# A change to a kernel

A Trainium2 kernel in raw Bass for eight cores. Each change is traced through the code before it is run; then its result is given, and at the end why.

## The inputs

From the reference program:

~~~python
D_MODEL = 2048
BATCH = 4
SEQ = 2048
DEPTH = 1
CHUNK = 64
HG_HEADS = 8
HG_DK = 128
HG_DV = 128
HG_WIDTH = HG_HEADS * HG_DV
AT_HEADS = 16
AT_DH = 64
AT_WIDTH = AT_HEADS * AT_DH
LEFT_CHUNKS = 8
BAND = (LEFT_CHUNKS + 1) * CHUNK
REL_CLIP = 256
N_REL = 2 * REL_CLIP + 1
D_FF = 4 * D_MODEL
N_BRANCH = 2
EPS = 1e-6
D_IN = 4 * HG_WIDTH + 3 * AT_WIDTH + N_BRANCH * D_MODEL
SPLIT_POINTS = (HG_WIDTH, 2 * HG_WIDTH, 3 * HG_WIDTH, 4 * HG_WIDTH,
                4 * HG_WIDTH + AT_WIDTH, 4 * HG_WIDTH + 2 * AT_WIDTH, 4 * HG_WIDTH + 3 * AT_WIDTH)
def setup_inputs(seed: int = 0) -> dict:
    key = jax.random.key(seed)
    ks = jax.random.split(key, 13)
    f32 = jnp.float32
    x = jax.random.normal(ks[0], (BATCH, SEQ, D_MODEL), f32)
    w_in = jax.random.normal(ks[1], (DEPTH, D_MODEL, D_IN), f32) * D_MODEL ** -0.5
    lb_logits = jax.random.normal(ks[2], (DEPTH + 1, HG_WIDTH), f32)
    hg_norm_w = 1.0 + 0.02 * jax.random.normal(ks[3], (DEPTH, HG_DV), f32)
    rel_bias = 0.1 * jax.random.normal(ks[4], (DEPTH, AT_HEADS, N_REL), f32)
    w_branch_a = jax.random.normal(ks[5], (DEPTH, HG_WIDTH, D_MODEL), f32) * HG_WIDTH ** -0.5
    w_branch_b = jax.random.normal(ks[6], (DEPTH, AT_WIDTH, D_MODEL), f32) * AT_WIDTH ** -0.5
    w_out = jax.random.normal(ks[7], (DEPTH, D_MODEL, D_MODEL), f32) * D_MODEL ** -0.5
    norm_mix_w = 1.0 + 0.02 * jax.random.normal(ks[8], (DEPTH, D_MODEL), f32)
    norm_mlp_w = 1.0 + 0.02 * jax.random.normal(ks[9], (DEPTH, D_MODEL), f32)
    w_up = jax.random.normal(ks[10], (DEPTH, D_MODEL, D_FF), f32) * D_MODEL ** -0.5
    w_down = jax.random.normal(ks[11], (DEPTH, D_FF, D_MODEL), f32) * D_FF ** -0.5
    norm_final_w = 1.0 + 0.02 * jax.random.normal(ks[12], (D_MODEL,), f32)
    return {"x": x, "w_in": w_in, "lb_logits": lb_logits, "hg_norm_w": hg_norm_w,
            "rel_bias": rel_bias, "w_branch_a": w_branch_a, "w_branch_b": w_branch_b,
            "w_out": w_out, "norm_mix_w": norm_mix_w, "norm_mlp_w": norm_mlp_w,
            "w_up": w_up, "w_down": w_down, "norm_final_w": norm_final_w}
~~~

## The kernel

This version passes the check below. Parts that the changes do not touch are left out, as marked.

~~~python
from contextlib import ExitStack
import numpy as np
import concourse.bass as bass
import concourse.mybir as mybir
from concourse.bass_utils import run_bass_kernel_spmd
F32 = mybir.dt.float32
BF16 = mybir.dt.bfloat16
AF = mybir.ActivationFunctionType
ALU = mybir.AluOpType
NEG = -30000.0
EPS = 1e-6
QS = 128.0 ** -0.5
SC = 64.0 ** -0.5
SB_LO = 16512
SB_HI = 229344
class Lay:
    def __init__(self, nc):
        self.nc = nc
        self.off = SB_LO
    def room(self, nbytes):
        at = (self.off + 63) // 64 * 64
        self.off = at + nbytes
        assert self.off <= SB_HI, self.off
        return at
# ... lines 25 to 37 left out
def build_nc():
    nc = bass.Bass("TRN2", target_bir_lowering=False)
    def din(name, shape):
        return nc.dram_tensor(name, shape, F32, kind="ExternalInput").ap()
# ... lines 42 to 58 left out
    out_d = nc.dram_tensor("out", [1024, 2048], F32, kind="ExternalOutput").ap()
    L = Lay(nc)
    ident_f = L.put("ident_f", [128], F32)
    ident_b = L.put("ident_b", [128], BF16)
# ... lines 63 to 86 left out
    xn = [L.put("xn_%s" % c, [2048], BF16) for c in "ab"]
# ... lines 88 to 133 left out
    PT = [L.put("PT_%s" % c, [640], BF16) for c in "abc"]
# ... lines 135 to 142 left out
    u2T = uT_own
    wmlp = L.put("wmlp_s", [2048], F32)
    hn = [L.put("hn_%s" % c, [2048], BF16) for c in "ab"]
# ... lines 146 to 148 left out
    rstd5 = L.put("rstd5", [8], F32)
    rr = [L.put("rr_%s" % c, [512], F32) for c in "ab"]
    ssq7 = L.put("ssq7", [8], F32)
    sd7 = L.put("sd7", [8], F32)
    rstd7 = L.put("rstd7", [8], F32)
    slots.append(L.put("wslot_d", [16, 512], BF16, at=H_off))
    hid = [L.put("hid_%s" % c, [4, 1024], BF16, at=H_off + 16384 + 8192 * i) for i, c in enumerate("ab")]
    wrep = L.put("wrep", [2048], F32, at=top3)
    ost = [L.put("ost_%s" % c, [2048], F32, at=H_off + 32768 + 8192 * i) for i, c in enumerate("abcd")]
    U_F, U_HG, U_AT, U_GT, U_OUT, U_MLP, NU = 2, 4, 12, 20, 36, 41, 73
    def slot_of(u):
        if u < 40:
            return u % 3
        if u == 40:
            return 0
        return (2, 1, 3, 0)[(u - U_MLP) % 4]
    w_count = []
    held = [0, 0, 0, 0]
# ... lines 167 to 169 left out
    def t_before(n):
        return 15 * (n // 2) + 8 * (n % 2)
    with ExitStack() as es:
        ps = es.enter_context(nc.psum_tensor("ps", [128, 4096], F32))
        bk = [ps[:, 512 * i:512 * (i + 1)] for i in range(8)]
        def sem(name):
            return es.enter_context(nc.semaphore(name))
        w_in_s = [sem("w_landed_%s" % c) for c in "abcd"]
        c_dma, c_pool, c_dve, c_act = sem("c_dma"), sem("c_pool"), sem("c_dve"), sem("c_act")
        x_in = [sem("x_in_%s" % c) for c in "abcd"]
        wmix_in = sem("wmix_in")
        n_ssq, n_sd, n_rstd, n_xn, n_tp, n_ea, n_ed = [sem("n_" + c) for c in ("ssq", "sd", "rstd", "xn", "tp", "ea", "ed")]
        v_p, v_a, v_d = sem("v_p"), sem("v_a"), sem("v_d")
        hp_f, hp_tr, hp_s = sem("hp_f"), sem("hp_tr"), sem("hp_s")
        ha_th, ha_kt = sem("ha_th"), sem("ha_kt")
        hd_g, hd_P, hd_k, hd_s, hd_one = sem("hd_g"), sem("hd_P"), sem("hd_k"), sem("hd_s"), sem("hd_one")
        (p_q, p_f, p_g, p_tr, p_u, p_A, p_o, p_ms) = [sem("p_" + c) for c in ("q", "f", "g", "tr", "u", "A", "o", "ms")]
        (a_th, a_sq, a_sg, a_lg, a_eb, a_en, a_tok, a_os, a_ln, a_rs) = [
            sem("a_" + c) for c in ("th", "sq", "sg", "lg", "eb", "en", "tok", "os", "ln", "rs")]
        (d_g, d_bb, d_kT, d_qT, d_As, d_T, d_om) = [sem("d_" + c) for c in ("g", "bb", "kT", "qT", "As", "T", "om")]
        l_sb, l_ya = sem("l_sb"), sem("l_ya")
        rbt_in = sem("rbt_in")
        t_qk, t_v, t_s, t_o, t_t = [sem("t_" + c) for c in ("qk", "v", "s", "o", "t")]
        ta_qk, td_qk, ta_v, ta_p, ta_y, td_s, td_r, td_y, td_i, tp_z = [
            sem("t" + c) for c in ("a_qk", "d_qk", "a_v", "a_p", "a_y", "d_s", "d_r", "d_y", "d_i", "p_z")]
        g_p, ga_g, gd_a, gd_b, gd_m = sem("g_p"), sem("ga_g"), sem("gd_a"), sem("gd_b"), sem("gd_m")
        h_in = [sem("h_in_%d" % t) for t in range(8)]
        wmlp_in = sem("wmlp_in")
        o_p, o_d = sem("o_p"), sem("o_d")
        m_ssq, m_sd, m_rstd, m_hn, m_tp, m_ea, m_ed = [sem("m_" + c) for c in ("ssq", "sd", "rstd", "hn", "tp", "ea", "ed")]
        u_p, u_r, u_h, y_p, y_d = sem("u_p"), sem("u_r"), sem("u_h"), sem("y_p"), sem("y_d")
        f_w, f_sq2, f_sd2, f_rs2, f_o = sem("f_w"), sem("f_sq2"), sem("f_sd2"), sem("f_rs2"), sem("f_o")
        out_s = [sem("out_%s" % c) for c in "abcd"]
        def ublk(b):
            if b == 0:
                return uT_h0, 0
            if b == 1:
                return uT_h1, 0
            return uT_own, (b - 2) * 512
        def seg_of(u, s):
            f = slots[slot_of(u)].rearrange("p k c -> p (k c)")
            return [f[:, s * 2048 + k * 128:s * 2048 + (k + 1) * 128] for k in range(16)]
        def chain(e, out, lhs, rhs, done):
            for i in range(len(lhs)):
                ins = e.matmul(out, lhsT=lhs[i], rhs=rhs[i], start=i == 0, stop=i == len(lhs) - 1)
            ins.then_inc(done, 1)
        def sync_program(e):
            def x_tile(i):
                e.dma_start(out=xts[i % 4], in_=xw[i * 128:(i + 1) * 128, :]).then_inc(x_in[i % 4], 16)
            x_tile(0)
            e.dma_start(out=wmix, in_=wmix_d).then_inc(wmix_in, 16)
            for dst, src in ((lbl, lbl_d), (hgw, hgw_d), (crep, crep_d), (hb, hb_d)):
                e.dma_start(out=dst, in_=src).then_inc(c_dma, 16)
            for i in range(1, 16):
                if i >= 4:
                    e.wait_ge(n_xn, i - 3)
                x_tile(i)
            e.wait_ge(p_o, 16)
            e.wait_ge(p_u, 16)
            e.dma_start(out=rbt, in_=rbt_d).then_inc(rbt_in, 16)
            e.wait_ge(t_t, 8)
            e.wait_ge(ta_y, 8)
            e.wait_ge(td_y, 128)
            for t in range(6):
                e.dma_start(out=hres[:, t, :], in_=xw[1024 + t * 128:1152 + t * 128, :]).then_inc(h_in[t], 16)
            e.wait_ge(g_p, 128)
            for t in range(6, 8):
                e.dma_start(out=hres[:, t, :], in_=xw[1024 + t * 128:1152 + t * 128, :]).then_inc(h_in[t], 16)
            e.dma_start(out=wmlp, in_=wmlp_d).then_inc(wmlp_in, 16)
            e.wait_ge(m_hn, 8)
            e.dma_start(out=wrep, in_=wfin_d).then_inc(f_w, 16)
            for t in range(8):
                e.wait_ge(f_o, t + 1)
                e.dma_start(out=out_d[t * 128:(t + 1) * 128, :], in_=ost[t % 4]).then_inc(out_s[t % 4], 16)
            for s in out_s:
                e.wait_ge(s, 32)
        def weight_loads(e, u):
            sl, done = slots[slot_of(u)], w_in_s[slot_of(u)]
            if u < U_AT:
                w, i, n = (w_v, u, 8192) if u < U_F else (w_f, u - U_F, 8192) if u < U_HG else (w_hg, u - U_HG, 6144)
                e.dma_start(out=sl.rearrange("p k c -> p (k c)")[:, 0:n], in_=w[i, :, :]).then_inc(done, 16)
            elif u < U_GT:
                e.dma_start(out=sl.rearrange("p k c -> p (k c)")[:, 0:6144], in_=w_at[u - U_AT, :, :]).then_inc(done, 16)
            elif u < U_OUT:
                e.dma_start(out=sl.rearrange("p k c -> p (k c)")[:, 0:6144], in_=w_gate[u - U_GT, :, :]).then_inc(done, 16)
            elif u < U_MLP:
                e.dma_start(out=sl.rearrange("p k c -> p (k c)"), in_=w_out[(u - U_OUT) % 4, :, :]).then_inc(done, 16)
            else:
                w = w_up if (u - U_MLP) % 2 == 0 else w_down
                e.dma_start(out=sl.rearrange("p k c -> p (k c)"), in_=w[(u - U_MLP) // 2, :, :]).then_inc(done, 16)
        def wait_unit_used(e, u):
            if u < U_F:
                e.wait_ge(v_p, 31 + u)
            elif u < U_HG:
                e.wait_ge(hp_f, 8 * (u - U_F + 1))
            elif u < U_AT:
                e.wait_ge(p_g, 2 * (u - U_HG + 1))
            elif u < U_GT:
                e.wait_ge(t_v, 3 * (u - U_AT + 1))
            elif u < U_OUT:
                e.wait_ge(g_p, 8 * (u - U_GT + 1))
            elif u < U_MLP:
                e.wait_ge(o_p, {36: 4, 37: 28, 38: 24, 39: 20, 40: 32}[u])
            elif (u - U_MLP) % 2 == 0:
                e.wait_ge(u_p, 8 * ((u - U_MLP) // 2 + 1))
            else:
                e.wait_ge(y_p, 8 * ((u - U_MLP) // 2 + 1))
        def pool_program(e):
# ... lines 278 to 283 left out
            e.wait_ge(c_pool, 2)
            e.tensor_copy(ident_b, ident_f).then_inc(c_pool, 1)
            e.memset(eps_c, EPS).then_inc(c_pool, 1)
            e.memset(rmask, 1.0).then_inc(c_pool, 1)
# ... lines 288 to 344 left out
                weight_loads(e, u)
            for u in range(45, NU):
                wait_unit_used(e, u - 4)
                weight_loads(e, u)
        def pool_ya(e, n):
            e.wait_ge(d_om, n + 1)
            e.wait_ge(a_sg, n + 1)
            e.tensor_tensor(out=yaT[:, n // 2, (n % 2) * 512:(n % 2) * 512 + 512], in0=f_om[n % 2], in1=f_sg[n % 3],
                            op=ALU.mult).then_inc(l_ya, 1)
        def pe_transpose(e, i):
            e.wait_ge(n_xn, i + 1)
            for half, drained in ((0, n_ea), (1, n_ed)):
                if i:
                    e.wait_ge(drained, i)
                bt = bk[6 + half].bitcast(BF16)
                for f in range(8):
                    g = 8 * half + f
                    ins = e.transpose(out=bt[:, f * 128:(f + 1) * 128], in_=xn[i % 2][:, g * 128:(g + 1) * 128], identity=ident_b)
                ins.then_inc(n_tp, 1)
        def tile_cols(i):
            uT, t0 = ublk(i // 4)
            return uT, slice(t0 + (i % 4) * 128, t0 + (i % 4) * 128 + 128)
        def pe_values(e, i):
            uT, ts = tile_cols(i)
            e.wait_ge(n_ea, i + 1)
            e.wait_ge(n_ed, i + 1)
            for g in range(2):
                if i == 0:
                    e.wait_ge(w_in_s[slot_of(g)], w_count[g])
                if i >= 3:
                    e.wait_ge(v_d if g else v_a, i - 2)
                chain(e, bk[(2 * i + g) % 6], [uT[:, k, ts] for k in range(16)], [slots[slot_of(g)][:, k, :] for k in range(16)], v_p)
        def pe_norm(e):
            pe_transpose(e, 0)
            for i in range(16):
                if i + 1 < 16:
                    pe_transpose(e, i + 1)
                pe_values(e, i)
        def pe_hist_tr(e, m):
            e.wait_ge(hd_k, m + 1)
            if m >= 2:
                e.wait_ge(ha_kt, m - 1)
            elif m == 1:
                e.wait_ge(n_ea, 16)
            bt = bk[3 + 3 * (m % 2)].bitcast(BF16)
            for j in range(4):
                ins = e.transpose(out=bt[:, j * 128:(j + 1) * 128], in_=h_kh[m % 2][:, j * 128:(j + 1) * 128], identity=ident_b)
            ins.then_inc(hp_tr, 1)
        def pe_hist_s(e, m):
            h, b = m // 2, 1 - m % 2
            e.wait_ge(ha_kt, m + 1)
            if m % 2 == 0 and h >= 2:
                e.wait_ge(hd_s, h - 1)
            for j in range(4):
                ins = e.matmul(bk[4 + h % 2][:, 0:128], lhsT=h_kt[m % 2][:, j, :], rhs=V_hg[:, 4 * b + j, h * 128:(h + 1) * 128],
                               start=m % 2 == 0 and j == 0, stop=m % 2 == 1 and j == 3)
            ins.then_inc(hp_s, 1)
        def pe_hist(e):
            e.wait_ge(v_a, 16)
            e.wait_ge(v_d, 16)
            for m in range(16):
# ... lines 406 to 409 left out
                if m >= 3:
                    e.wait_ge(ha_th, m - 2)
                uT = uT_h1 if b else uT_h0
                chain(e, bk[m % 3], [slots[slot_of(u)][:, k, (h % 4) * 128:(h % 4 + 1) * 128] for k in range(16)],
                      [uT[:, k, :] for k in range(16)], hp_f)
                if m >= 2:
                    pe_hist_tr(e, m - 2)
                if m >= 3:
                    pe_hist_s(e, m - 3)
        def own_proj(e, n, s, b, done, part=(0, 16)):
            h, t0 = n // 2, (n % 2) * 512
            w = seg_of(U_HG + h, s)
            for k in range(*part):
                ins = e.matmul(bk[b], lhsT=w[k], rhs=uT_own[:, k, t0:t0 + 512], start=k == 0, stop=k == 15)
            if part[1] == 16:
                ins.then_inc(done, 1)
        def pe_f(e, n):
            if n % 2 == 0:
                e.wait_ge(w_in_s[slot_of(U_HG + n // 2)], w_count[U_HG + n // 2])
            if n:
                e.wait_ge(a_th, n)
            else:
                e.wait_ge(ha_th, 16)
            own_proj(e, n, 1, 0, p_f)
        def pe_q(e, n, part=(0, 16)):
            if n == 0:
                e.wait_ge(w_in_s[slot_of(U_HG)], w_count[U_HG])
                e.wait_ge(ha_th, 14)
            elif part[0] == 0:
                e.wait_ge(a_sq, n)
            own_proj(e, n, 0, 1, p_q, part)
        def pe_g(e, n):
            if n:
                e.wait_ge(a_sg, n)
            else:
                e.wait_ge(ha_th, 15)
            own_proj(e, n, 2, 2, p_g)
# ... lines 447 to 465 left out
        def pe_u(e, n):
            e.wait_ge(a_tok, n + 1)
            if n:
                e.wait_ge(d_T, t_before(n))
            h, b = n // 2, n % 2
            for c in range(8 - b):
                j, rows = c // 2, slice(c % 2 * 64, c % 2 * 64 + 64)
                ins = e.matmul(bk[5 + c % 2][:, j * 128:(j + 1) * 128], lhsT=b_tok[n % 2][rows, j, :],
                               rhs=V_hg[rows, 8 + 4 * b + j, h * 128:(h + 1) * 128], start=True, stop=True)
            ins.then_inc(p_u, 1)
# ... lines 476 to 488 left out
        def pe_ms(e, n):
            e.wait_ge(a_os, n + 1)
            if n < 15:
                e.wait_ge(d_As, n + 2)
            e.matmul(bk[4], lhsT=ones_b, rhs=b_os, start=True, stop=True).then_inc(p_ms, 1)
# ... lines 494 to 521 left out
        def pe_scores(e, j, n):
            v, qt, hh = 16 * j + n, n // 2, n % 2
            rows = slice(hh * 64, hh * 64 + 64)
            if v >= 3:
                e.wait_ge(ta_p, v - 2)
            for o in range(5):
                kt = qt + 4 - o
                out = bk[2 * (v % 3)][:, o * 128:(o + 1) * 128] if o < 3 else bk[2 * (v % 3) + 1][:, (o - 3) * 128:(o - 2) * 128]
                ins = e.matmul(out, lhsT=akT[rows, kt * 128:(kt + 1) * 128], rhs=aqT[rows, qt * 128:(qt + 1) * 128],
                               start=True, stop=True)
            ins.then_inc(t_s, 1)
# ... lines 533 to 585 left out
        def pe_gates(e):
# ... lines 587 to 589 left out
            for i in range(32):
                m, b, ts = i // 2, 4 * (i % 2), slice((i % 2) * 512, (i % 2) * 512 + 512)
                sl = slots[slot_of(U_GT + m)].rearrange("p k c -> p (k c)")[:, 0:6144].rearrange("p (k c) -> p k c", c=128)
                if i % 2 == 0:
                    e.wait_ge(w_in_s[slot_of(U_GT + m)], w_count[U_GT + m])
                if i >= 2:
                    e.wait_ge(ga_g, 2 * (i - 2) + 1)
                chain(e, bk[b], [sl[:, k, :] for k in range(16)], [uT_own[:, k, ts] for k in range(16)], g_p)
                if i >= 2:
                    e.wait_ge(ga_g, 2 * (i - 2) + 2)
                chain(e, bk[b + 1], [sl[:, 16 + k, :] for k in range(16)], [uT_own[:, k, ts] for k in range(16)], g_p)
                if i >= 2:
                    e.wait_ge(gd_a, i - 1)
                chain(e, bk[b + 2], [sl[:, 32 + k, :] for k in range(8)], [yaT[:, k, ts] for k in range(8)], g_p)
                if i >= 2:
                    e.wait_ge(gd_b, i - 1)
                chain(e, bk[b + 3], [sl[:, 40 + k, :] for k in range(8)], [ybT[:, k, ts] for k in range(8)], g_p)
        def out_group(i):
            if i < 16:
                return i % 4, U_OUT + i // 4
            return 4 + i % 4, (39, 38, 37, 40)[i // 4 - 4]
        def pe_out_group(e, i):
            t, u = out_group(i)
            sl = slots[slot_of(u)]
            if i % 4 == 0:
                e.wait_ge(w_in_s[slot_of(u)], w_count[u])
            if i >= 6:
                e.wait_ge(o_d, i - 5)
            chain(e, bk[i % 6], [mergedT[:, k, t * 128:(t + 1) * 128] for k in range(16)], [sl[:, k, :] for k in range(16)], o_p)
        def pe_hn(e, t):
            e.wait_ge(m_hn, t + 1)
            if t:
                e.wait_ge(m_ea, t)
            for f in range(8):
                ins = e.transpose(out=bk[6].bitcast(BF16)[:, f * 128:(f + 1) * 128], in_=hn[t % 2][:, f * 128:(f + 1) * 128], identity=ident_b)
            ins.then_inc(m_tp, 1)
            if t:
                e.wait_ge(m_ed, t)
            for f in range(8):
                ins = e.transpose(out=bk[7].bitcast(BF16)[:, f * 128:(f + 1) * 128], in_=hn[t % 2][:, (8 + f) * 128:(9 + f) * 128], identity=ident_b)
            ins.then_inc(m_tp, 1)
        def pe_out(e):
            e.wait_ge(gd_m, 32)
            for i in range(32):
                pe_out_group(e, i)
                if i in (19, 21, 23, 25):
                    pe_hn(e, (i - 19) // 2)
        def pe_up(e, fb, un):
            half, fi, i = un // 4, un % 4, 8 * fb + un
            u = U_MLP + 2 * fb
            sl = slots[slot_of(u)]
            if un == 0:
                e.wait_ge(w_in_s[slot_of(u)], w_count[u])
            if i >= 4:
                e.wait_ge(u_r, i - 3)
            elif fb == 0:
                e.wait_ge(o_d, 32)
            if fb == 0 and un in (0, 4):
                e.wait_ge(m_ea, 4 + un)
                e.wait_ge(m_ed, 4 + un)
            chain(e, bk[i % 4], [sl[:, k, fi * 128:(fi + 1) * 128] for k in range(16)],
                  [u2T[:, k, half * 512:(half + 1) * 512] for k in range(16)], u_p)
        def pe_mlp(e):
            for un in range(8):
                pe_up(e, 0, un)
                if un < 4:
                    pe_hn(e, 4 + un)
            for fb in range(16):
                u = U_MLP + 2 * fb + 1
                sb = slots[slot_of(u)].rearrange("p (k g) c -> p k (g c)", g=4)
                e.wait_ge(w_in_s[slot_of(u)], w_count[u])
                for t in range(8):
                    i = 8 * fb + t
                    if t in (0, 4):
                        e.wait_ge(u_h, 8 * fb + 4 + t)
                    if i:
                        e.wait_ge(y_d, i)
                    elif fb == 0:
                        e.wait_ge(m_ea, 8)
                        e.wait_ge(m_ed, 8)
                    for k in range(4):
                        for cg in range(4):
                            ins = e.matmul(bk[4 + cg], lhsT=hid[fb % 2][:, k, t * 128:(t + 1) * 128], rhs=sb[:, k, cg * 512:(cg + 1) * 512],
                                           start=k == 0, stop=k == 3)
                    ins.then_inc(y_p, 1)
                    if fb + 1 < 16:
                        pe_up(e, fb + 1, t)
        def tensor_program(e):
            e.wait_ge(c_pool, 12)
            pe_norm(e)
            pe_hist(e)
            pe_own(e)
            pe_attn(e)
            pe_gates(e)
            pe_out(e)
            pe_mlp(e)
        def act_norm_row(e, i, row, junk, ssq, sd, s_ssq, s_sd):
            e.activation(out=junk, in_=row, func=AF.Square, accum_out=ssq[:, i:i + 1]).then_inc(s_ssq, 1)
            e.wait_ge(s_ssq, i + 1)
            e.activation(out=sd[:, i:i + 1], in_=ssq[:, i:i + 1], func=AF.Sqrt, bias=eps_c[:, 0:1], scale=1.0 / 2048.0).then_inc(s_sd, 1)
        def act_norm(e):
            def row(i):
                e.wait_ge(x_in[i % 4], 16 * (i // 4 + 1))
                act_norm_row(e, i, xts[i % 4], junk0, ssq0, sd0, n_ssq, n_sd)
            def values(i):
                e.wait_ge(v_p, 2 * i + 1)
                e.activation(out=V_hg[:, i, 0:512], in_=bk[(2 * i) % 6], func=AF.Copy).then_inc(v_a, 1)
            row(0)
            row(1)
            for i in range(16):
                uT, ts = tile_cols(i)
                e.wait_ge(n_tp, 2 * i + 1)
                e.activation(out=uT[:, 0:8, ts], in_=bk[6].bitcast(BF16).rearrange("p (a b) -> p a b", b=128), func=AF.Copy).then_inc(n_ea, 1)
                if i + 2 < 16:
                    row(i + 2)
                if i:
                    values(i - 1)
            values(15)
        def act_hist_kt(e, m):
            e.wait_ge(hp_tr, m + 1)
            if m >= 2:
                e.wait_ge(hp_s, m - 1)
            e.activation(out=h_kt[m % 2], in_=bk[3 + 3 * (m % 2)].bitcast(BF16)[:, 0:512].rearrange("p (a b) -> p a b", b=128),
                         func=AF.Copy).then_inc(ha_kt, 1)
        def act_hist(e):
            for m in range(16):
                e.wait_ge(hp_f, m + 1)
                if m >= 2:
                    e.wait_ge(hd_k, m - 1)
                e.activation(out=h_th[m % 2], in_=bk[m % 3], func=AF.Tanh, scale=0.5).then_inc(ha_th, 1)
                if m >= 2:
                    act_hist_kt(e, m - 2)
        def act_th(e, n):
            e.wait_ge(p_f, n + 1)
            if n >= 2:
                e.wait_ge(d_kT, n - 1)
            e.activation(out=f_g[n % 2], in_=bk[0], func=AF.Tanh, scale=0.5).then_inc(a_th, 1)
        def act_silu_q(e, n):
            e.wait_ge(p_q, n + 1)
            if n >= 2:
                e.wait_ge(d_qT, n - 1)
            e.activation(out=f_sq[n % 2], in_=bk[1], func=AF.Silu).then_inc(a_sq, 1)
        def act_silu_g(e, n):
            e.wait_ge(p_g, n + 1)
            if n >= 3:
                e.wait_ge(l_ya, n - 2)
            e.activation(out=f_sg[n % 3], in_=bk[2], func=AF.Silu).then_inc(a_sg, 1)
        def act_ln(e, n):
            e.wait_ge(d_g, n + 1)
            if n:
                e.wait_ge(d_bb, n)
            e.activation(out=f_lg, in_=f_g[n % 2], func=AF.Ln).then_inc(a_lg, 1)
        def act_exps(e, n):
            e.wait_ge(d_bb, n + 1)
            if n >= 3:
                e.wait_ge(d_T, t_before(n - 2) + 1)
                e.wait_ge(l_sb, 3 * (n - 2) + 1)
                e.wait_ge(d_qT, n - 2)
            e.activation(out=f_eb[n % 3], in_=f_bb, func=AF.Exp).then_inc(a_eb, 1)
            if n:
                e.wait_ge(d_kT, n)
            e.activation(out=f_en, in_=f_bb, func=AF.Exp, scale=-1.0).then_inc(a_en, 1)
        def act_tok(e, n):
            e.wait_ge(p_tr, n + 1)
            if n >= 2:
                e.wait_ge(p_u, n - 1)
            e.activation(out=b_tok[n % 2], in_=bk[3].bitcast(BF16)[:, 0:512].rearrange("p (a b) -> p a b", b=128),
                         func=AF.Copy).then_inc(a_tok, 1)
        def act_square(e, n):
            e.wait_ge(p_o, n + 1)
            if n:
                e.wait_ge(p_ms, n)
            e.activation(out=b_os, in_=bk[7], func=AF.Square).then_inc(a_os, 1)
        def act_ms(e, n):
            e.wait_ge(p_ms, n + 1)
            if n:
                e.wait_ge(d_om, n)
            e.activation(out=f_os, in_=bk[4], func=AF.Ln, bias=eps_c[:, 0:1]).then_inc(a_ln, 1)
            e.wait_ge(a_ln, n + 1)
            e.activation(out=f_os, in_=f_os, func=AF.Exp, scale=-0.5).then_inc(a_rs, 1)
        def act_own(e):
            act_silu_q(e, 0)
# ... lines 772 to 793 left out
        def act_probs(e, j, n):
# ... lines 795 to 813 left out
            if hist[3] == hist[4]:
                bias = (cbh if hist[3] else crep)[:, head:head + 1]
                e.activation(out=PT[u][:, 384:640], in_=far[:, 0:256], func=AF.Exp, bias=bias, scale=SC).then_inc(ta_p, 1)
            else:
                e.activation(out=PT[u][:, 384:512], in_=far[:, 0:128], func=AF.Exp, bias=(cbh if hist[3] else crep)[:, head:head + 1], scale=SC)
                e.activation(out=PT[u][:, 512:640], in_=far[:, 128:256], func=AF.Exp,
                             bias=(cbh if hist[4] else crep)[:, head:head + 1], scale=SC).then_inc(ta_p, 1)
        def act_attn(e):
            bt = bk[6].bitcast(BF16)
            e.wait_ge(td_i, 4)
            for j in range(8):
                for i in (0, 2, 4):
# ... lines 826 to 828 left out
                    dst = aqT[:, 0:512] if i == 0 else akT[:, (i - 2) * 512:(i - 1) * 512]
                    e.activation(out=dst, in_=bk[6], func=AF.Copy).then_inc(ta_qk, 1)
                for wg in range(3):
                    e.wait_ge(t_v, 3 * j + wg + 1)
                    if j:
                        e.wait_ge(t_o, 16 * j)
                    e.activation(out=Vext[:, wg * 4:(wg + 1) * 4, :, 0:64],
                                 in_=bk[6 + (5 + wg) % 2].rearrange("p (a b c) -> p a b c", b=2, c=64), func=AF.Copy).then_inc(ta_v, 1)
                for n in range(16):
                    act_probs(e, j, n)
                e.wait_ge(t_t, j + 1)
                e.activation(out=ybT[:, j, :], in_=bt, func=AF.Copy).then_inc(ta_y, 1)
        def act_gates(e):
            for i in range(32):
                b = 4 * (i % 2)
                if i >= 2:
                    e.wait_ge(gd_m, i - 1)
                e.wait_ge(g_p, 4 * i + 1)
                e.activation(out=g_a[i % 2], in_=bk[b], func=AF.Sigmoid).then_inc(ga_g, 1)
                e.wait_ge(g_p, 4 * i + 2)
                e.activation(out=g_b[i % 2], in_=bk[b + 1], func=AF.Sigmoid).then_inc(ga_g, 1)
        def act_hn(e, t):
            e.wait_ge(o_d, 13 + t if t < 4 else 25 + t)
            act_norm_row(e, t, hres[:, t, :], junk5, ssq5, sd5, m_ssq, m_sd)
        def act_hn_out(e, t):
            e.wait_ge(m_tp, 2 * t + 1)
            e.activation(out=u2T[:, 0:8, t * 128:(t + 1) * 128], in_=bk[6].bitcast(BF16).rearrange("p (a b) -> p a b", b=128),
                         func=AF.Copy).then_inc(m_ea, 1)
        def act_up(e, i):
            e.wait_ge(u_p, i + 1)
            if i >= 2:
                e.wait_ge(u_h, i - 1)
            e.activation(out=rr[i % 2], in_=bk[i % 4], func=AF.Relu).then_inc(u_r, 1)
        def scalar_program(e):
            e.wait_ge(c_dve, 1)
            e.activation(out=lbw[:, 8:16], in_=lbw[:, 0:8], func=AF.Exp, scale=-1.0).then_inc(c_act, 1)
            e.wait_ge(c_act, 1)
            e.activation(out=lbw[:, 0:8], in_=lbw[:, 0:8], func=AF.Exp).then_inc(c_act, 1)
            e.wait_ge(c_pool, 12)
            act_norm(e)
            act_hist(e)
            act_own(e)
            act_attn(e)
            e.wait_ge(td_y, 128)
            act_gates(e)
            e.wait_ge(g_p, 128)
            for t in range(4):
                act_hn(e, t)
                if t:
                    act_hn_out(e, t - 1)
            act_hn_out(e, 3)
            act_hn(e, 4)
            act_hn(e, 5)
            act_hn(e, 6)
            act_up(e, 0)
            act_hn_out(e, 4)
            act_hn(e, 7)
            for i in range(1, 4):
                act_up(e, i)
                act_hn_out(e, 4 + i)
            for i in range(4, 128):
                act_up(e, i)
            for t in range(8):
                e.wait_ge(y_d, 121 + t)
                act_norm_row(e, t, hres[:, t, :], junk5, ssq7, sd7, f_sq2, f_sd2)
        def dve_norm(e):
            def row(i):
                e.wait_ge(n_sd, i + 1)
                e.reciprocal(rstd0[:, i:i + 1], sd0[:, i:i + 1]).then_inc(n_rstd, 1)
                e.wait_ge(n_rstd, i + 1)
                if i >= 2:
                    e.wait_ge(n_tp, 2 * (i - 1))
                e.scalar_tensor_tensor(out=xn[i % 2], in0=xts[i % 4], scalar=rstd0[:, i:i + 1], in1=wmix, op0=ALU.mult,
                                       op1=ALU.mult).then_inc(n_xn, 1)
            def values(i):
                e.wait_ge(v_p, 2 * i + 2)
                e.tensor_copy(V_hg[:, i, 512:1024], bk[(2 * i + 1) % 6]).then_inc(v_d, 1)
            e.wait_ge(wmix_in, 16)
            row(0)
            row(1)
            for i in range(16):
                uT, ts = tile_cols(i)
                e.wait_ge(n_tp, 2 * i + 2)
                e.tensor_copy(uT[:, 8:16, ts], bk[7].bitcast(BF16).rearrange("p (a b) -> p a b", b=128)).then_inc(n_ed, 1)
                if i + 2 < 16:
                    row(i + 2)
                if i:
                    values(i - 1)
            values(15)
        def dve_hist_s(e, h):
            e.wait_ge(hp_s, 2 * h + 2)
            e.tensor_scalar(out=S0[:, h, :], in0=bk[4 + h % 2][:, 0:128], scalar1=-1.0, scalar2=None, op0=ALU.mult).then_inc(hd_s, 1)
        def dve_hist(e):
            e.memset(h_P[:, 1024:1025], 1.0).then_inc(hd_one, 1)
            e.wait_ge(hd_one, 1)
            for m in range(16):
                h, b = m // 2, 1 - m % 2
                t0, th = b * 512, h_th[m % 2]
                e.wait_ge(ha_th, m + 1)
                e.tensor_scalar(out=th, in0=th, scalar1=hom[:, h:h + 1], scalar2=lbm[:, h:h + 1], op0=ALU.mult, op1=ALU.add).then_inc(hd_g, 1)
                e.wait_ge(hd_g, m + 1)
                if m:
                    e.wait_ge(hd_P, m)
                e.tensor_tensor_scan(out=h_P[:, t0:t0 + 512][:, ::-1], data0=th[:, ::-1], data1=zeros.broadcast_to([128, 512]),
                                     initial=h_P[:, t0 + 512:t0 + 513], op0=ALU.mult, op1=ALU.add).then_inc(hd_P, 1)
                e.wait_ge(hd_P, m + 1)
                if m >= 2:
                    e.wait_ge(hp_tr, m - 1)
                e.scalar_tensor_tensor(out=h_kh[m % 2], in0=th, scalar=1.0, in1=h_P[:, t0 + 1:t0 + 513], op0=ALU.subtract,
                                       op1=ALU.mult).then_inc(hd_k, 1)
                if m >= 5 and m % 2 == 1:
                    dve_hist_s(e, (m - 5) // 2)
        def dve_g(e, n):
            h = n // 2
            e.wait_ge(a_th, n + 1)
            e.tensor_scalar(out=f_g[n % 2], in0=f_g[n % 2], scalar1=hom[:, h:h + 1], scalar2=lbm[:, h:h + 1], op0=ALU.mult,
                            op1=ALU.add).then_inc(d_g, 1)
        def dve_scan(e, n):
            e.wait_ge(a_lg, n + 1)
            if n:
                e.wait_ge(a_en, n)
            e.tensor_tensor_scan(out=f_bb, data0=rmask, data1=f_lg, initial=0.0, op0=ALU.mult, op1=ALU.add).then_inc(d_bb, 1)
        def dve_kq(e, n):
            e.wait_ge(a_en, n + 1)
            e.wait_ge(d_g, n + 1)
            if n >= 2:
                e.wait_ge(p_A, n - 1)
                e.wait_ge(p_tr, n - 1)
            e.scalar_tensor_tensor(out=b_kT[n % 2], in0=f_g[n % 2], scalar=1.0, in1=f_en, op0=ALU.subtract, op1=ALU.mult).then_inc(d_kT, 1)
            e.wait_ge(a_sq, n + 1)
            e.wait_ge(a_eb, n + 1)
            if n >= 2:
                e.wait_ge(p_o, n - 1)
            e.scalar_tensor_tensor(out=b_qT[n % 2], in0=f_sq[n % 2], scalar=QS, in1=f_eb[n % 3], op0=ALU.mult, op1=ALU.mult).then_inc(d_qT, 1)
        def dve_As(e, n):
            e.wait_ge(p_A, n + 1)
            if n >= 2:
                e.wait_ge(p_o, n - 1)
            e.tensor_tensor(out=b_As[n % 2], in0=bk[4], in1=maskA, op=ALU.mult).then_inc(d_As, 1)
# ... lines 968 to 983 left out
        def dve_om(e, n):
            e.wait_ge(a_rs, n + 1)
            if n >= 2:
                e.wait_ge(l_ya, n - 1)
            e.scalar_tensor_tensor(out=f_om[n % 2], in0=bk[7], scalar=hgw[:, 0:1], in1=f_os, op0=ALU.mult, op1=ALU.mult).then_inc(d_om, 1)
# ... lines 989 to 1006 left out
        def dve_scores(e, j, n):
            v, hh = 16 * j + n, n % 2
            e.wait_ge(t_s, v + 1)
            if v >= 3:
                e.wait_ge(ta_p, v - 2)
            e.scalar_tensor_tensor(out=tmpS[v % 3], in0=bk[2 * (v % 3)][:, 0:384], scalar=SC, in1=rbt[:, 2 * j + hh, :], op0=ALU.mult,
                                   op1=ALU.add).then_inc(td_s, 1)
# ... lines 1014 to 1058 left out
        def dve_down(e, i):
            t = i % 8
            e.wait_ge(y_p, i + 1)
            if i >= 8:
                e.wait_ge(y_d, i - 7)
            e.tensor_tensor(out=hres[:, t, :], in0=hres[:, t, :], in1=ps[:, 2048:4096], op=ALU.add).then_inc(y_d, 1)
        def dve_square(e, i):
            fb, un = i // 8, i % 8
            half, fi = un // 4, un % 4
            e.wait_ge(u_r, i + 1)
            if fb >= 2:
                e.wait_ge(y_p, 8 * (fb - 1))
            elif i == 0:
                e.wait_ge(o_p, 32)
            e.tensor_tensor(out=hid[fb % 2][:, fi, half * 512:(half + 1) * 512], in0=rr[i % 2], in1=rr[i % 2], op=ALU.mult).then_inc(u_h, 1)
        def dve_out_add(e, i):
            t, u = out_group(i)
            cg = (u - U_OUT) % 4
            e.wait_ge(o_p, i + 1)
            if i in (0, 1, 2, 3, 16, 17, 18, 19):
                e.wait_ge(h_in[t], 16)
            else:
                e.wait_ge(o_d, i - 3)
            hv = hres[:, t, cg * 512:(cg + 1) * 512]
            e.tensor_tensor(out=hv, in0=hv, in1=bk[i % 6], op=ALU.add).then_inc(o_d, 1)
        def dve_hn(e, t):
            if t == 0:
                e.wait_ge(wmlp_in, 16)
            e.wait_ge(m_sd, t + 1)
            e.reciprocal(rstd5[:, t:t + 1], sd5[:, t:t + 1]).then_inc(m_rstd, 1)
            e.wait_ge(m_rstd, t + 1)
            if t >= 2:
                e.wait_ge(m_tp, 2 * (t - 1))
            e.scalar_tensor_tensor(out=hn[t % 2], in0=hres[:, t, :], scalar=rstd5[:, t:t + 1], in1=wmlp, op0=ALU.mult,
                                   op1=ALU.mult).then_inc(m_hn, 1)
        def dve_hn_out(e, t):
            e.wait_ge(m_tp, 2 * t + 2)
            e.tensor_copy(u2T[:, 8:16, t * 128:(t + 1) * 128], bk[7].bitcast(BF16).rearrange("p (a b) -> p a b", b=128)).then_inc(m_ed, 1)
        def dve_final(e, t):
            e.wait_ge(f_sd2, t + 1)
            e.reciprocal(rstd7[:, t:t + 1], sd7[:, t:t + 1]).then_inc(f_rs2, 1)
            e.wait_ge(f_rs2, t + 1)
            if t >= 4:
                e.wait_ge(out_s[t % 4], 16)
            e.scalar_tensor_tensor(out=ost[t % 4], in0=hres[:, t, :], scalar=rstd7[:, t:t + 1], in1=wrep, op0=ALU.mult,
                                   op1=ALU.mult).then_inc(f_o, 1)
        def vector_program(e):
# ... lines 1106 to 1119 left out
            dve_hist(e)
            dve_own(e)
            dve_attn(e)
            e.wait_ge(ta_p, 128)
            dve_gates(e)
            for i in range(32):
                dve_out_add(e, i)
                if i in (17, 19, 21, 23):
                    dve_hn(e, (i - 17) // 2)
                if i in (20, 22, 24, 26):
                    dve_hn_out(e, (i - 20) // 2)
            dve_hn(e, 4)
            dve_hn(e, 5)
            dve_square(e, 0)
            dve_hn_out(e, 4)
            dve_hn(e, 6)
            dve_square(e, 1)
            dve_hn_out(e, 5)
            dve_hn(e, 7)
            dve_square(e, 2)
            dve_hn_out(e, 6)
            dve_square(e, 3)
            dve_hn_out(e, 7)
            for i in range(4, 8):
                dve_square(e, i)
            for i in range(120):
                dve_down(e, i)
                dve_square(e, i + 8)
            e.wait_ge(u_p, 128)
            e.wait_ge(f_w, 16)
            for t in range(8):
                dve_down(e, 120 + t)
# ... lines 1152 to 1154 left out
        with nc.Block() as block:
            @block.sync
            def _(e):
                sync_program(e)
            @block.tensor
            def _(e):
                tensor_program(e)
            @block.scalar
            def _(e):
                scalar_program(e)
            @block.vector
            def _(e):
                vector_program(e)
            @block.gpsimd
            def _(e):
                pool_program(e)
    return nc
def _host_prep(inputs):
    x = np.asarray(inputs["x"], dtype=np.float32)
# ... lines 1174 to 1189 left out
    def tiles(w, cols):
        w = np.asarray(w, np.float32)
        kt, nb = w.shape[0] // 128, w.shape[1] // cols
        return w.reshape(kt, 128, nb, cols).transpose(2, 1, 0, 3)
# ... lines 1194 to 1210 left out
        b, half = c // 2, c % 2
# ... lines 1212 to 1221 left out
_NC_CACHE = {}
def kernel(**inputs):
    in_maps = _host_prep(inputs)
    if "nc" not in _NC_CACHE:
        _NC_CACHE["nc"] = build_nc()
    nc = _NC_CACHE["nc"]
    res = run_bass_kernel_spmd(nc, in_maps, core_ids=list(range(8)))
    out = np.zeros((4, 2048, 2048), np.float32)
    for c in range(8):
        b, half = c // 2, c % 2
        out[b, half * 1024:(half + 1) * 1024] = res.results[c]["out"]
    return out
~~~

## The check

Each version is built for the chip and then run in the instruction-level simulator with its race detector on. The run must end, and the outputs must be finite and agree with the reference within bounds. A version can fail by a data race, a semaphore race, a deadlock, NaN or inf, wrong values, a read of memory that it has not written, or a refusal by the build. The simulator fills memory that was never written with NaN and refuses most reads of bytes that still belong to an earlier tile.

## Change 1, to the kernel above

~~~diff
--- before.py
+++ after.py
@@ -178,7 +178,8 @@
         c_dma, c_pool, c_dve, c_act = sem("c_dma"), sem("c_pool"), sem("c_dve"), sem("c_act")
         x_in = [sem("x_in_%s" % c) for c in "abcd"]
         wmix_in = sem("wmix_in")
-        n_ssq, n_sd, n_rstd, n_xn, n_tp, n_ea, n_ed = [sem("n_" + c) for c in ("ssq", "sd", "rstd", "xn", "tp", "ea", "ed")]
+        n_ssq, n_sd, n_rstd, n_xn = [sem("n_" + c) for c in ("ssq", "sd", "rstd", "xn")]
+        n_t = [sem("n_t_%s" % c) for c in "ab"]
         v_p, v_a, v_d = sem("v_p"), sem("v_a"), sem("v_d")
         hp_f, hp_tr, hp_s = sem("hp_f"), sem("hp_tr"), sem("hp_s")
         ha_th, ha_kt = sem("ha_th"), sem("ha_kt")
@@ -196,7 +197,8 @@
         h_in = [sem("h_in_%d" % t) for t in range(8)]
         wmlp_in = sem("wmlp_in")
         o_p, o_d = sem("o_p"), sem("o_d")
-        m_ssq, m_sd, m_rstd, m_hn, m_tp, m_ea, m_ed = [sem("m_" + c) for c in ("ssq", "sd", "rstd", "hn", "tp", "ea", "ed")]
+        m_ssq, m_sd, m_rstd, m_hn = [sem("m_" + c) for c in ("ssq", "sd", "rstd", "hn")]
+        m_t = [sem("m_t_%s" % c) for c in "ab"]
         u_p, u_r, u_h, y_p, y_d = sem("u_p"), sem("u_r"), sem("u_h"), sem("y_p"), sem("y_d")
         f_w, f_sq2, f_sd2, f_rs2, f_o = sem("f_w"), sem("f_sq2"), sem("f_sd2"), sem("f_rs2"), sem("f_o")
         out_s = [sem("out_%s" % c) for c in "abcd"]
@@ -209,6 +211,9 @@
         def seg_of(u, s):
             f = slots[slot_of(u)].rearrange("p k c -> p (k c)")
             return [f[:, s * 2048 + k * 128:s * 2048 + (k + 1) * 128] for k in range(16)]
+        def tile_cols(i):
+            uT, t0 = ublk(i // 4)
+            return uT, slice(t0 + (i % 4) * 128, t0 + (i % 4) * 128 + 128)
         def chain(e, out, lhs, rhs, done):
             for i in range(len(lhs)):
                 ins = e.matmul(out, lhsT=lhs[i], rhs=rhs[i], start=i == 0, stop=i == len(lhs) - 1)
@@ -220,10 +225,14 @@
             e.dma_start(out=wmix, in_=wmix_d).then_inc(wmix_in, 16)
             for dst, src in ((lbl, lbl_d), (hgw, hgw_d), (crep, crep_d), (hb, hb_d)):
                 e.dma_start(out=dst, in_=src).then_inc(c_dma, 16)
-            for i in range(1, 16):
-                if i >= 4:
-                    e.wait_ge(n_xn, i - 3)
+            for i in range(1, 4):
                 x_tile(i)
+            for i in range(16):
+                uT, ts = tile_cols(i)
+                e.wait_ge(n_xn, i + 1)
+                e.dma_start_transpose(out=uT[:, :, ts], in_=xn[i % 2]).then_inc(n_t[i % 2], 16)
+                if i + 4 < 16:
+                    x_tile(i + 4)
             e.wait_ge(p_o, 16)
             e.wait_ge(p_u, 16)
             e.dma_start(out=rbt, in_=rbt_d).then_inc(rbt_in, 16)
@@ -236,7 +245,9 @@
             for t in range(6, 8):
                 e.dma_start(out=hres[:, t, :], in_=xw[1024 + t * 128:1152 + t * 128, :]).then_inc(h_in[t], 16)
             e.dma_start(out=wmlp, in_=wmlp_d).then_inc(wmlp_in, 16)
-            e.wait_ge(m_hn, 8)
+            for t in range(8):
+                e.wait_ge(m_hn, t + 1)
+                e.dma_start_transpose(out=u2T[:, :, t * 128:(t + 1) * 128], in_=hn[t % 2]).then_inc(m_t[t % 2], 16)
             e.dma_start(out=wrep, in_=wfin_d).then_inc(f_w, 16)
             for t in range(8):
                 e.wait_ge(f_o, t + 1)
@@ -351,23 +362,9 @@
             e.wait_ge(a_sg, n + 1)
             e.tensor_tensor(out=yaT[:, n // 2, (n % 2) * 512:(n % 2) * 512 + 512], in0=f_om[n % 2], in1=f_sg[n % 3],
                             op=ALU.mult).then_inc(l_ya, 1)
-        def pe_transpose(e, i):
-            e.wait_ge(n_xn, i + 1)
-            for half, drained in ((0, n_ea), (1, n_ed)):
-                if i:
-                    e.wait_ge(drained, i)
-                bt = bk[6 + half].bitcast(BF16)
-                for f in range(8):
-                    g = 8 * half + f
-                    ins = e.transpose(out=bt[:, f * 128:(f + 1) * 128], in_=xn[i % 2][:, g * 128:(g + 1) * 128], identity=ident_b)
-                ins.then_inc(n_tp, 1)
-        def tile_cols(i):
-            uT, t0 = ublk(i // 4)
-            return uT, slice(t0 + (i % 4) * 128, t0 + (i % 4) * 128 + 128)
         def pe_values(e, i):
             uT, ts = tile_cols(i)
-            e.wait_ge(n_ea, i + 1)
-            e.wait_ge(n_ed, i + 1)
+            e.wait_ge(n_t[i % 2], 16 * (i // 2 + 1))
             for g in range(2):
                 if i == 0:
                     e.wait_ge(w_in_s[slot_of(g)], w_count[g])
@@ -375,17 +372,12 @@
                     e.wait_ge(v_d if g else v_a, i - 2)
                 chain(e, bk[(2 * i + g) % 6], [uT[:, k, ts] for k in range(16)], [slots[slot_of(g)][:, k, :] for k in range(16)], v_p)
         def pe_norm(e):
-            pe_transpose(e, 0)
             for i in range(16):
-                if i + 1 < 16:
-                    pe_transpose(e, i + 1)
                 pe_values(e, i)
         def pe_hist_tr(e, m):
             e.wait_ge(hd_k, m + 1)
             if m >= 2:
                 e.wait_ge(ha_kt, m - 1)
-            elif m == 1:
-                e.wait_ge(n_ea, 16)
             bt = bk[3 + 3 * (m % 2)].bitcast(BF16)
             for j in range(4):
                 ins = e.transpose(out=bt[:, j * 128:(j + 1) * 128], in_=h_kh[m % 2][:, j * 128:(j + 1) * 128], identity=ident_b)
@@ -616,24 +608,10 @@
             if i >= 6:
                 e.wait_ge(o_d, i - 5)
             chain(e, bk[i % 6], [mergedT[:, k, t * 128:(t + 1) * 128] for k in range(16)], [sl[:, k, :] for k in range(16)], o_p)
-        def pe_hn(e, t):
-            e.wait_ge(m_hn, t + 1)
-            if t:
-                e.wait_ge(m_ea, t)
-            for f in range(8):
-                ins = e.transpose(out=bk[6].bitcast(BF16)[:, f * 128:(f + 1) * 128], in_=hn[t % 2][:, f * 128:(f + 1) * 128], identity=ident_b)
-            ins.then_inc(m_tp, 1)
-            if t:
-                e.wait_ge(m_ed, t)
-            for f in range(8):
-                ins = e.transpose(out=bk[7].bitcast(BF16)[:, f * 128:(f + 1) * 128], in_=hn[t % 2][:, (8 + f) * 128:(9 + f) * 128], identity=ident_b)
-            ins.then_inc(m_tp, 1)
         def pe_out(e):
             e.wait_ge(gd_m, 32)
             for i in range(32):
                 pe_out_group(e, i)
-                if i in (19, 21, 23, 25):
-                    pe_hn(e, (i - 19) // 2)
         def pe_up(e, fb, un):
             half, fi, i = un // 4, un % 4, 8 * fb + un
             u = U_MLP + 2 * fb
@@ -645,15 +623,13 @@
             elif fb == 0:
                 e.wait_ge(o_d, 32)
             if fb == 0 and un in (0, 4):
-                e.wait_ge(m_ea, 4 + un)
-                e.wait_ge(m_ed, 4 + un)
+                for both in m_t:
+                    e.wait_ge(both, 8 * (4 + un))
             chain(e, bk[i % 4], [sl[:, k, fi * 128:(fi + 1) * 128] for k in range(16)],
                   [u2T[:, k, half * 512:(half + 1) * 512] for k in range(16)], u_p)
         def pe_mlp(e):
             for un in range(8):
                 pe_up(e, 0, un)
-                if un < 4:
-                    pe_hn(e, 4 + un)
             for fb in range(16):
                 u = U_MLP + 2 * fb + 1
                 sb = slots[slot_of(u)].rearrange("p (k g) c -> p k (g c)", g=4)
@@ -664,9 +640,6 @@
                         e.wait_ge(u_h, 8 * fb + 4 + t)
                     if i:
                         e.wait_ge(y_d, i)
-                    elif fb == 0:
-                        e.wait_ge(m_ea, 8)
-                        e.wait_ge(m_ed, 8)
                     for k in range(4):
                         for cg in range(4):
                             ins = e.matmul(bk[4 + cg], lhsT=hid[fb % 2][:, k, t * 128:(t + 1) * 128], rhs=sb[:, k, cg * 512:(cg + 1) * 512],
@@ -697,9 +670,6 @@
             row(0)
             row(1)
             for i in range(16):
-                uT, ts = tile_cols(i)
-                e.wait_ge(n_tp, 2 * i + 1)
-                e.activation(out=uT[:, 0:8, ts], in_=bk[6].bitcast(BF16).rearrange("p (a b) -> p a b", b=128), func=AF.Copy).then_inc(n_ea, 1)
                 if i + 2 < 16:
                     row(i + 2)
                 if i:
@@ -850,10 +820,6 @@
         def act_hn(e, t):
             e.wait_ge(o_d, 13 + t if t < 4 else 25 + t)
             act_norm_row(e, t, hres[:, t, :], junk5, ssq5, sd5, m_ssq, m_sd)
-        def act_hn_out(e, t):
-            e.wait_ge(m_tp, 2 * t + 1)
-            e.activation(out=u2T[:, 0:8, t * 128:(t + 1) * 128], in_=bk[6].bitcast(BF16).rearrange("p (a b) -> p a b", b=128),
-                         func=AF.Copy).then_inc(m_ea, 1)
         def act_up(e, i):
             e.wait_ge(u_p, i + 1)
             if i >= 2:
@@ -874,18 +840,13 @@
             e.wait_ge(g_p, 128)
             for t in range(4):
                 act_hn(e, t)
-                if t:
-                    act_hn_out(e, t - 1)
-            act_hn_out(e, 3)
             act_hn(e, 4)
             act_hn(e, 5)
             act_hn(e, 6)
             act_up(e, 0)
-            act_hn_out(e, 4)
             act_hn(e, 7)
             for i in range(1, 4):
                 act_up(e, i)
-                act_hn_out(e, 4 + i)
             for i in range(4, 128):
                 act_up(e, i)
             for t in range(8):
@@ -897,7 +858,7 @@
                 e.reciprocal(rstd0[:, i:i + 1], sd0[:, i:i + 1]).then_inc(n_rstd, 1)
                 e.wait_ge(n_rstd, i + 1)
                 if i >= 2:
-                    e.wait_ge(n_tp, 2 * (i - 1))
+                    e.wait_ge(n_t[i % 2], 16 * (i // 2))
                 e.scalar_tensor_tensor(out=xn[i % 2], in0=xts[i % 4], scalar=rstd0[:, i:i + 1], in1=wmix, op0=ALU.mult,
                                        op1=ALU.mult).then_inc(n_xn, 1)
             def values(i):
@@ -907,9 +868,6 @@
             row(0)
             row(1)
             for i in range(16):
-                uT, ts = tile_cols(i)
-                e.wait_ge(n_tp, 2 * i + 2)
-                e.tensor_copy(uT[:, 8:16, ts], bk[7].bitcast(BF16).rearrange("p (a b) -> p a b", b=128)).then_inc(n_ed, 1)
                 if i + 2 < 16:
                     row(i + 2)
                 if i:
@@ -1088,12 +1046,9 @@
             e.reciprocal(rstd5[:, t:t + 1], sd5[:, t:t + 1]).then_inc(m_rstd, 1)
             e.wait_ge(m_rstd, t + 1)
             if t >= 2:
-                e.wait_ge(m_tp, 2 * (t - 1))
+                e.wait_ge(m_t[t % 2], 16 * (t // 2))
             e.scalar_tensor_tensor(out=hn[t % 2], in0=hres[:, t, :], scalar=rstd5[:, t:t + 1], in1=wmlp, op0=ALU.mult,
                                    op1=ALU.mult).then_inc(m_hn, 1)
-        def dve_hn_out(e, t):
-            e.wait_ge(m_tp, 2 * t + 2)
-            e.tensor_copy(u2T[:, 8:16, t * 128:(t + 1) * 128], bk[7].bitcast(BF16).rearrange("p (a b) -> p a b", b=128)).then_inc(m_ed, 1)
         def dve_final(e, t):
             e.wait_ge(f_sd2, t + 1)
             e.reciprocal(rstd7[:, t:t + 1], sd7[:, t:t + 1]).then_inc(f_rs2, 1)
@@ -1126,20 +1081,14 @@
                 dve_out_add(e, i)
                 if i in (17, 19, 21, 23):
                     dve_hn(e, (i - 17) // 2)
-                if i in (20, 22, 24, 26):
-                    dve_hn_out(e, (i - 20) // 2)
             dve_hn(e, 4)
             dve_hn(e, 5)
             dve_square(e, 0)
-            dve_hn_out(e, 4)
             dve_hn(e, 6)
             dve_square(e, 1)
-            dve_hn_out(e, 5)
             dve_hn(e, 7)
             dve_square(e, 2)
-            dve_hn_out(e, 6)
             dve_square(e, 3)
-            dve_hn_out(e, 7)
             for i in range(4, 8):
                 dve_square(e, i)
             for i in range(120):
~~~

### Trace

1. The diff, hunk by hunk.
- Semaphores `n_tp, n_ea, n_ed` become `n_t[0..1]`; `m_tp, m_ea, m_ed` become `m_t[0..1]`.
- `tile_cols` moves up, unchanged.
- `sync_program`: loads tiles 0 to 3, then 16 trips of wait, `dma_start_transpose` from `xn[i % 2]` into `uT[:, :, ts]`, and load i+4. Later 8 such transposes go from `hn` into `u2T`.
- `pe_transpose` and `pe_hn` go; `pe_values` and `pe_up` wait on `n_t` and `m_t`. Three waits on banks 6 and 7 go (one in `pe_hist_tr` at m == 1, two at the first down matmul).
- ScalarE and VectorE drains of banks 6 and 7 go, with their `n_tp` and `m_tp` waits.
- `row` in `dve_norm` and `dve_hn` wait on `n_t` and `m_t` before rewriting `xn` and `hn`.

2. Operand legality. `in_=xn[i % 2]` is BF16 [128, 2048]; the destination slice is [128 partitions, 16, 128], each run 128 elements or 256 bytes. The old TensorE copies of bitcast BF16 filled the same bytes. The Trainium skill says the plain DMA transpose needs a queue of SP or ACT, an SBUF destination, a 2-byte dtype, partitions in multiples of 16 and 32-byte alignment. SP issues it, 128 partitions are used, tile starts are multiples of 256 bytes, and `room` aligns to 64 bytes. No cast: source and destination are both BF16, as far as the old transposes of the same tensors show. SBUF to SBUF is a described use of the X-bar. The exact shape convention of the 3-D output is builder behaviour; element order must be `out[p, k, t] = in[t, k*128+p]`, the natural block order.

3. Two transposing streams in flight would corrupt each other silently. All 24 transposes are issued in `sync_program` on SP; ACT and Pool show none. Ordinary loads beside a transpose are harmless. One stream, so this hazard does not arise; `pool_program` is partly unseen, but the diff does not alter it there.

4. `n_t` counts. Trip i=0: `wait_ge(n_xn, 1)`, transpose, `n_t[0]` to 16. i=1: `n_t[1]` to 16. i=2: waits `n_xn` 3. Can tile 2 raise `n_t[0]` before tile 0 is complete, so that 16 is met by a mixture? `row(2)` holds `e.wait_ge(n_t[i % 2], 16 * (i // 2))` = `n_t[0]` >= 16 before `xn[0]` is written and `n_xn` reaches 3. So tile 2 is issued only after tile 0's full 16. Middle trip i=9: `row(9)` waits `n_t[1]` >= 64, tiles 1, 3, 5, 7. Last, i=15: waits 112, ends at 128. `pe_values(15)` waits 16*(7+1) = 128. Every wait names a full count and only one transpose per semaphore is in flight. The same wait covers the rewriting of `xn`.

5. `xts` reuse. Tile i+4 is loaded after `n_xn` >= i+1, the same count as the old `i - 3`. The reader `Square` of tile i precedes `n_sd`, then `n_rstd`, then `n_xn`, so it has also finished. i=11 loads tile 15; `11 + 4 < 16` holds, and 12 does not. All 16 tiles are loaded once.

6. Does the norm phase stall? VectorE trip i runs `row(i+2)`, then `values(i-1)`. `row(2)` needs `n_t[0]` 16, which needs `n_xn` 1 from `row(0)`. `row(4)` needs `x_in[0]` 32 through ScalarE, loaded after `n_xn` 1. TensorE `pe_values(3)` needs `v_a`, `v_d` 1 from `values(0)` in trip 1, behind `row(3)`, which needs tile 1 only. No value wait feeds back into a transpose except through this order, so the chain moves forward to tile 15.

7. Removed waits in the norm and history phases. `n_ea` 16 in `pe_hist_tr` guarded bank 6. Banks 6 and 7 now have no writer in `pe_norm`: `pe_values` uses `(2 * i + g) % 6`. Bank 3 is guarded by `v_a` 16 and `v_d` 16 in `pe_hist`. Readers of `uT_h0`, `uT_h1` and `uT_own` on TensorE come after `pe_values(15)`, whose waits cover all tiles of both parities. Could a history buffer overlay `xn` while a transpose reads it? `dve_hist` starts after `values(15)`, which waits `v_p` 32, and ScalarE after `v_p` 31, both after the last `n_t` wait. Covered.

8. `m_t` counts. `dve_hn(t)` for t >= 2 waits 16*(t//2): t=2 waits 16, t=4 waits 32, t=7 waits 48 on `m_t[1]`. As in step 4, one transpose per parity is in flight. `pe_up` un=0 waits 32 on both: tiles 0 to 3. un=4 waits 64: all eight. The first half reads columns 0 to 511, exactly tiles 0 to 3; tiles 4 to 7 write columns 512 to 1023 at that time, disjoint.

9. Writes to `u2T = uT_own` before old readers finish? Its last reads are the gate chains. `sync_program` waits `g_p` 128 earlier, and `m_hn` 1 comes behind `o_d` too. Ordered by completion of the matmuls.

10. Deadlock in the MLP head. ScalarE: `act_hn` 0 to 3 need `o_d` 13 to 16; VectorE's `dve_hn(0)` sits after add 17, so 18 adds exist. `dve_hn(2)` after add 21 needs tile 0's transpose, which SP issues after `m_hn` 1; SP's earlier waits (`g_p` 128) are met. TensorE runs `pe_out` up to group 27 without help from transposes; group 28 waits for `o_d` 23, whose add comes after `dve_hn(2)` and so after tile 0's transpose. Then VectorE: hn 4, 5, `dve_square(0)` needing `u_r` 1. ScalarE reaches `act_up(0)` after `o_d` 31; `pe_up(0,0)` needs `m_t` 32, tiles 0 to 3. Next hn 6 needs tile 4, square 1 needs `u_r` 2 from `act_up(1)` after `act_hn(7)` (`o_d` 32), then hn 7 needs tile 5. `pe_up` un=4 needs tile 7, issued after `m_hn` 8, which needs only un 0 and 1. `act_up(2)` needs `u_h` 1. No cycle.

11. The down phase lost waits on `m_ea`, `m_ed` 8 for banks 6 and 7. Their last users are gate groups at b+2, b+3 with b=4, read out before `gd_m` 32, which `pe_out` awaits. Banks 4 and 5 were read by `dve_out_add`, covered by `o_d` 32 in `pe_up(0,0)`. `hid` is guarded by `u_h`. The first write is clear.

12. `wrep` still follows `m_hn` 8, the last trip of the new loop. Whether unseen lines still name `n_ea` or `m_tp` cannot be read; the diff shows every printed use replaced.

13. Weighing. No race, mixed count or cycle was found. The riskiest new access is the strided 3-D transpose into `uT[:, :, ts]`, whose form depends on the builder; its ordering is closed by `e.wait_ge(n_t[i % 2], 16 * (i // 2 + 1))`. Forecast: it should pass, with refusal by the build or a different block order as the remaining doubt.

Verdict before the run: it passes the check (chance of passing: 74 in 100).

### Result

The version passed the check. It also gave the right result on a Trainium2 chip.

## Why change 1 passed

A near version failed with a semaphore race:

~~~text
SemaphoreRace: DVE (I-15497) waits for semaphore $117 n_t >= 16, which can be met by SP (I-168) (incremented it to 16) and also by SP (I-171) (incremented it to 32): on hardware the wait may pass after either.
~~~

From that version to this one (the hunks that bear on the fault; 4 others are left out):

~~~diff
--- before.py
+++ after.py
@@ -179,5 +179,6 @@
         x_in = [sem("x_in_%s" % c) for c in "abcd"]
         wmix_in = sem("wmix_in")
-        n_ssq, n_sd, n_rstd, n_xn, n_t = [sem("n_" + c) for c in ("ssq", "sd", "rstd", "xn", "t")]
+        n_ssq, n_sd, n_rstd, n_xn = [sem("n_" + c) for c in ("ssq", "sd", "rstd", "xn")]
+        n_t = [sem("n_t_%s" % c) for c in "ab"]
         v_p, v_a, v_d = sem("v_p"), sem("v_a"), sem("v_d")
         hp_f, hp_tr, hp_s = sem("hp_f"), sem("hp_tr"), sem("hp_s")
@@ -229,5 +231,5 @@
                 uT, ts = tile_cols(i)
                 e.wait_ge(n_xn, i + 1)
-                e.dma_start_transpose(out=uT[:, :, ts], in_=xn[i % 2]).then_inc(n_t, 16)
+                e.dma_start_transpose(out=uT[:, :, ts], in_=xn[i % 2]).then_inc(n_t[i % 2], 16)
                 if i + 4 < 16:
                     x_tile(i + 4)
@@ -363,5 +365,5 @@
         def pe_values(e, i):
             uT, ts = tile_cols(i)
-            e.wait_ge(n_t, 16 * (i + 1))
+            e.wait_ge(n_t[i % 2], 16 * (i // 2 + 1))
             for g in range(2):
                 if i == 0:
@@ -856,5 +859,5 @@
                 e.wait_ge(n_rstd, i + 1)
                 if i >= 2:
-                    e.wait_ge(n_t, 16 * (i - 1))
+                    e.wait_ge(n_t[i % 2], 16 * (i // 2))
                 e.scalar_tensor_tensor(out=xn[i % 2], in0=xts[i % 4], scalar=rstd0[:, i:i + 1], in1=wmix, op0=ALU.mult,
                                        op1=ALU.mult).then_inc(n_xn, 1)
~~~

The riskiest spot is the completion count of the new transposes. `sync_program` issues the transpose of tile i once `n_xn` reaches i+1, without waiting for the transpose before it, so tiles 0 and 1 can be in flight together.

With one `n_t`, as in the near version, VectorE's `e.wait_ge(n_t, 16 * (i - 1))` at i=2 asks for 16. The message names that wait on DVE and two SP increments, to 16 and to 32, either of which can meet it. The Trainium skill's DMA page gives the chip's side: increments come from engines that finish independently, so two DMAs sharing a semaphore can fill a count before the first has landed. `xn[0]` could then be rewritten while its transpose still reads it.

The passing version uses `.then_inc(n_t[i % 2], 16)` and waits `n_t[i % 2]` for `16 * (i // 2)` before rewriting `xn[i % 2]`. Tile 2 cannot be normalised, and so not transposed, before tile 0's full 16. Each semaphore therefore has one transpose in flight, and 16, 32 up to 128 each have one meaning. `m_t` follows the same scheme over `hn`, ending at 64 per parity. The message names only `n_t`; a failure on a single `m_t` was not run separately.

The trace in hindsight. The forecast was right. Step 4 decided it: it asked whether tile 2 could fill tile 0's count and closed that with `row(2)`'s wait on `n_t[0]`; step 8 did the same for `m_t`. Its counts recompute: `row(9)` waits 64, `row(15)` waits 112, `pe_values(15)` waits 128, `pe_up` waits 32 and 64. Two details are wrong, without effect on the verdict. Step 7 says that the waits of `pe_values(15)` cover both parities, but it waits on `n_t[1]` only; the even tiles are covered by the wait of `pe_values(14)` for 128 on `n_t[0]`, earlier on TensorE. Step 2 speaks of old TensorE copies, but TensorE transposed into PSUM, and ScalarE and VectorE copied from there into `uT`. The doubt in steps 2 and 13 about the 3-D output's block order is settled: the values were right, on the chip also. Steps 3 and 12 rested partly on left-out lines, and step 11's bank 6 and 7 readout leans on unprinted `dve_gates`.

To carry over. When engine copies are replaced by DMAs that can be in flight together, check for each wait that every increment it does not count is ordered after the wait or after the increments it counts: here a semaphore per buffer parity, with the buffer's rewrite waiting for that semaphore's full count.
